# A change to a kernel

A Trainium2 kernel in raw Bass. Each change is traced through the code before it is run; then its result is given, and at the end why.

## The inputs

From the reference program:

~~~python
D_MODEL = 1024
BATCH = 1
SEQ = 512
DEPTH = 2
HEAD_DIM = 64
PLE_DIM = 256
GRID_W = 64
ROPE_THETA = 10000.0
RMS_EPS = 1e-6
D_FF = 2816
A_HEADS = 12
A_KV_HEADS = 4
A_GROUP = A_HEADS // A_KV_HEADS
A_RADIUS = 128
B_PAIRS = ((128, 1), (512, 4), (2048, 16))
B_SLOTS = 4
B_HEADS = B_SLOTS * len(B_PAIRS)
C_HEADS = D_MODEL // HEAD_DIM
NA_KH = 8
NA_KW = 16
A_Q = A_HEADS * HEAD_DIM
A_KV = A_KV_HEADS * HEAD_DIM
B_W = B_HEADS * HEAD_DIM
AB_IN = A_Q + 2 * A_KV + 3 * B_W
AB_OUT = A_Q + B_SLOTS * HEAD_DIM
C_IN = 3 * C_HEADS * HEAD_DIM
C_OUT = C_HEADS * HEAD_DIM
N_EVEN = (DEPTH + 1) // 2
N_ODD = DEPTH // 2
NEG_INF = -1e30
DEPTH_2 = 1
EPS = 1e-6
D_MIX = D_MODEL
HG_HEADS = 4
HG_DK = 128
HG_DV = 128
HG_WIDTH = HG_HEADS * HG_DV
HG_CHUNK = 64
NSA_HEADS = 8
NSA_KV_GROUPS = 2
NSA_HD = 64
NSA_WIDTH = NSA_HEADS * NSA_HD
NSA_KV = NSA_KV_GROUPS * NSA_HD
CMP_BLOCK = 32
CMP_STRIDE = 16
CMP_HIDDEN = 256
SEL_BLOCK = 64
N_SEL = 16
WINDOW = 512
Q_BLOCK = 128
TOP_K = 8
def setup_inputs(seed=0):
    out = dict(first_inputs(seed))
    for name, value in second_inputs(seed + 1).items():
        if name != "x":
            out[name + "_2"] = value
    return out
def setup_inputs(seed=0):
    import zlib
    import numpy as np
    out = dict(_drawn_inputs(seed))
    spreads = {}
    factors = {'sink_a': 56.32,
     'norm1_g_2': 2.969,
     'hg_norm_g_2': 16.467,
     'cmp_pos_k_2': 8.0,
     'cmp_b1_k_2': 60.97,
     'cmp_pos_v_2': 14.085,
     'cmp_b1_v_2': 64.0,
     'final_g_2': 7.93,
     'norm2_g_2': 4.7,
     'router_bias_2': 3.366}
    for name, (base, spread) in spreads.items():
        noise = np.random.default_rng([zlib.crc32(name.encode()), seed]).standard_normal(out[name].shape)
        drawn = base * np.exp(spread * noise) if base else spread * noise
        out[name] = __import__('jax').numpy.asarray(drawn.astype(out[name].dtype))
    for name, factor in factors.items():
        out[name] = (out[name] * factor).astype(out[name].dtype)
    return out
~~~

## The kernel

This version passes the check below. Parts that the changes do not touch are left out, as marked.

~~~python
from contextlib import ExitStack, contextmanager
import numpy as np
import concourse.bass as bass
from concourse import mybir
ALU = mybir.AluOpType
ACT = mybir.ActivationFunctionType
AX = mybir.AxisListType
F32 = mybir.dt.float32
F32R = mybir.dt.float32r
I32 = mybir.dt.int32
BF16 = mybir.dt.bfloat16
P = 128
# ... lines 13 to 71 left out
PART_AT = {n: KD * k for k, n in enumerate(PARTS)}
# ... lines 73 to 97 left out
def block_kernel(nc, dr, out, stop_at=None):
    with ExitStack() as ctx:
# ... lines 100 to 133 left out
        ps_t = ctx.enter_context(nc.psum_tensor("ps", [P, 8 * T], F32))
# ... lines 135 to 141 left out
        ps = tiles(ps_t[:, :], T)
# ... lines 143 to 212 left out
        def plan_ab():
# ... lines 214 to 217 left out
            for p in range(6):
                for t in range(TT):
                    lo, hi = max(t - 1, 0), min(t + 2, TT)
                    n, a, b = (hi - lo) * P, (lo - t + 1) * P, 2 * (len(units) % 2)
                    units.append(dict(
# ... lines 223 to 228 left out
                        pair=p, t=t))
            for p in range(2):
                for t in range(TT):
                    tk = slice(t * P, t * P + P)
                    c0 = [[256 + (4 * g + 2 * p + hf) * HD for g in range(3)] for hf in range(2)]
                    units.append(dict(
# ... lines 235 to 242 left out
                        pair=6 + p, t=t))
            return units
        C_LO = [0, 64, 192, 256]
        def plan_c():
# ... lines 247 to 249 left out
            for p in range(8):
                for t in range(TT):
                    lo, b = C_LO[t], 2 * (len(units) % 2)
                    slot = len(units) // 2 % 3
                    units.append(dict(
# ... lines 255 to 261 left out
                        pair=p, t=t))
# ... lines 263 to 274 left out
        def plan_n():
# ... lines 276 to 280 left out
            for p in range(4):
                for t in range(TT):
                    n, tk = (t + 1) * P, slice(t * P, t * P + P)
                    units.append(dict(
                        mms=[(2 * g + hf, n, qr[rows[hf], p, tk], kk[rows[hf], g, 0:n]) for g in range(2) for hf in range(2)],
                        mask=mask[:, N_MASK + 384 - t * P:N_MASK + 512], n=n, pair=p, t=t, first=t == 0, last=t == TT - 1,
# ... lines 287 to 292 left out
        fo = {n: sem(f"fo_{n}") for n in ("sc_ready", "sc_read", "exps", "pt_ready", "pts_act", "pts_dve", "pv", "out", "rden", "rden_wide")}
        at = pairs = 0
# ... lines 295 to 299 left out
        for name, units in (("ab", plan_ab()), ("c", plan_c())):
            step = 1 if name == "ab" else 2
            for j in range(len(units) + step):
                if j < len(units):
# ... lines 304 to 306 left out
                    un["pieces"] = [(*piece("dve" if (j % 2 == 1 if n == 4 else k == 1) else "act"), 4 * k, min(4 * k + 4, n))
                                    for k in range((n + 3) // 4)]
                if j >= step and units[j - step]["last"]:
                    units[j - step]["spread"] = piece("act")
            FOLDED[name] = dict(units=units, at=at, pairs=pairs, qkv=sem(f"{name}_qkv"))
            at += len(units)
            pairs += units[-1]["pair"] + 1
        att = {n: sem(f"att_{n}") for n in ("mask_in", "qkv", "sc_ready", "sc_read", "exps", "probs", "pt_ready", "pts", "pv", "out",
                                            "c_ready", "c_less", "c_exp", "c_probs")}
        n_units, C_AT, turns_n = plan_n(), 3, 0
        for j, un in enumerate(n_units):
            un["pieces"] = list(range(turns_n, turns_n + un["t"] + 1))
# ... lines 319 to 323 left out
        spread_at = [un["spread"][0] for f in FOLDED.values() for un in f["units"] if un["last"]]
# ... lines 325 to 345 left out
        hg = {n: sem(f"hg_{n}") for n in ("mask_in", "row", "lbe", "decay", "qk", "mul", "rect", "x_near", "x_far", "x_sb", "pv",
                                          "o_sq", "o_sum", "o_std", "o_gain", "o_out", "q", "k")}
        cm = {n: sem(f"cm_{n}") for n in ("blk", "step")}
        rt = {n: sem(f"rt_{n}") for n in ("lg_sig",)}
        moe = {n: sem(f"moe_{n}") for n in ("sil_hid", "dn_in")}
        tab = {n: sem(f"tab_{n}") for n in (
# ... lines 352 to 356 left out
            "pairs",
# ... lines 358 to 395 left out
        row = {(t, 0): sh_tok[:, t, :] for t in range(TT)}
# ... lines 397 to 404 left out
        before, iota_t = mask[:, 0:P], mask[:, P:P + T]
# ... lines 406 to 449 left out
        def each_unit(eng, phase, part, work=None, lead=None, beside=0, hook=None):
            n = BASE[phase][1]
            step = 6 if phase.startswith("down") else 2
# ... lines 453 to 456 left out
            def turn(i, last):
                for j in range(step):
                    if lead is not None and isinstance(i, int) and j == 1:
                        lead()
                    if not last or j + 2 < step:
                        part(phase, i, step, j + 2, floats((j + 2) % step))
                    if work is not None:
                        work(i, j)
            turns = n // step if ahead else n // step - 1
# ... lines 466 to 485 left out
            if not ahead:
                turn(n // step - 1, True)
        @block.sync
        def _(sp):
# ... lines 490 to 538 left out
            for st in STAGES:
# ... lines 540 to 556 left out
                elif st == "mix_1":
# ... lines 558 to 574 left out
                    for n in range(3, 16):
                        sp.wait_ge(fo["sc_read"], 2 * (FOLDED["c"]["at"] + 2 * (n - 2)))
# ... lines 577 to 682 left out
        def _(pe):
# ... lines 684 to 694 left out
            def keep_clock(bank, n, add=False):
                z = zeros[:, :].bitcast(BF16)
                for _ in range(n):
                    nc.tensor.matmul(ps[:, bank, 0:2 * P], z[:, 0:P], z[:, 0:2 * P], start=not add, stop=not add)
# ... lines 699 to 754 left out
            def dense(phase, operand):
                wh, wl = ([tiles(w[s], P) for s in range(2)] for w in (w_hi, w_lo))
                at = PART_AT[operand]
                def product(s, w, x, k, start=False, stop=False):
                    return nc.tensor.matmul(ps[:, s, :], w[s][:, k, :], x[:, k, :], start=start, stop=stop)
                def upper_x(s, k):
                    pe.wait_ge(x_hi_ready, at + k + 1)
                    product(s, wh, x_hi, k, start=(k == 0))
                    product(s, wl, x_hi, k)
                def lower_x(s, k):
                    pe.wait_ge(x_ready, at + k + 1)
# ... lines 766 to 825 left out
                if operand == "ffn1_0":
                    spread_factor(operand)
                    keep_clock(4, 26)
# ... lines 829 to 893 left out
                            last = three(ps[:, 2 + m, :], wh[:, f - f0, :], wl[:, f - f0, :], hid_hi[:, f, :], hid_lo[:, f, :],
                                         f == 0, f == NF - 1)
                        last.then_inc(units_done, 1)
            def folded(name):
                a = FOLDED[name]
                units, at, evacuated = a["units"], a["at"], {"act": fo["pts_act"], "dve": fo["pts_dve"]}
                v = f"v_{name}"
                pe.wait_ge(evac_done, u(v) + 2 + CHUNKS[v][-1]["first"])
                keep_clock(4 * (len(CHUNKS[v]) % 2 == 0), 12 if name == "ab" else 24)
                pe.wait_ge(a["qkv"], 1)
                def bank_free(k):
                    if k >= 2:
                        eng, n = owner[k - 2]
                        pe.wait_ge(evacuated[eng], n)
                def scores(i):
                    un = units[i]
                    if i > un["before"]:
                        pe.wait_ge(fo["sc_read"], 2 * (at + i - un["before"]))
                    for b, c, n, q, kk in un["mms"]:
                        last = nc.tensor.matmul(ps[:, b, c:c + n], q, kk, start=True, stop=True)
                    last.then_inc(fo["sc_ready"], 1)
                def turn(j):
                    un = units[j]
                    pe.wait_ge(fo["exps"], 2 * (at + j + 1))
                    for k, _, _, c0, c1 in un["pieces"]:
                        bank_free(k)
                        for c in range(c0, c1):
                            hf, at_s, _ = un["chunks"][c]
                            last = nc.tensor.transpose(ps[:, 4 + k % 2, (c - c0) * P:(c - c0) * P + P],
                                                       scores_of(name, j, hf)[:, at_s:at_s + P], eye[:, :])
                        last.then_inc(fo["pt_ready"], 1)
                def values(j):
                    un = units[j]
                    n = a["pairs"] + un["pair"]
                    for _, eng, m, _, _ in un["pieces"]:
                        pe.wait_ge(evacuated[eng], m)
                    if un["first"] and n >= 2:
                        pe.wait_ge(fo["out"], n - 1)
                    if j in (1, len(units) // 2 + 1) and name == "c":
                        pe.wait_ge(v_shifted[j // (len(units) // 2)], 32)
                    nk = len(un["chunks"])
                    for c, (hf, _, v) in enumerate(un["chunks"]):
# ... lines 936 to 943 stand in the diff
                            last = nc.tensor.transpose(ps[:, 4 + k % 2, t * P:t * P + P], rden_wide[n % 2][:, t * P:t * P + P], eye[:, :])
                        last.then_inc(fo["pt_ready"], 1)
                step = 1 if name == "ab" else 2
                late = 3 if name == "ab" else 4
                for i in range(0, len(units) + late, step):
                    if i < len(units):
                        for j in range(i, i + step):
                            scores(j)
                    if i == 0 and name == "ab":
                        keep_clock(7, 12)
                    if 2 <= i <= len(units) + 1:
# ... lines 955 to 962 stand in the diff
                if hd == 0:
                    pe.wait_ge(hg["x_sb"], 2)
                else:
                    pe.wait_ge(hg["o_std"], hd)
                if hd == 2:
                    pe.wait_ge(att["qkv"], 1)
                for t in range(TT):
                    last = nc.tensor.matmul(hg_sum[hd][:, t:t + 1], sq[:, hd % 2, t * P:t * P + P], ones[:, 0:1], start=True, stop=True)
                last.then_inc(hg["o_sum"], 1)
            def head_rows(hd):
                pe.wait_ge(factor, FACTOR_AT[f"head{hd}"] + 1)
                if hd in (1, 2):
                    pe.wait_ge(hg["o_out"], hd)
                token_rows(7 if hd == 3 else 6, hg_inv[hd]).then_inc(factor, 1)
            def gated():
                units = n_units
                pe.wait_ge(att["qkv"], 1)
                pe.wait_ge(hg["x_sb"], 8)
                def turn(k, srcs):
                    if k >= 2:
                        pe.wait_ge(att["pts"], k - 1)
                    for c, src in enumerate(srcs):
                        last = nc.tensor.transpose(ps[:, 4 + k % 2, c * P:c * P + P], src, eye[:, :])
                    last.then_inc(att["pt_ready"], 1)
                for i in range(len(units) + 3):
                    if i < len(units):
                        for k, (b, n, q, kk) in enumerate(units[i]["mms"]):
                            if i > 0:
                                pe.wait_ge(att["sc_read"], 4 * i + k - 3)
                            nc.tensor.matmul(ps[:, b, 0:n], q, kk, start=True, stop=True).then_inc(att["sc_ready"], 1)
                    if i == 0:
                        head_sum(3)
                        head_rows(2)
                    if i == 1:
                        pe.wait_ge(hg["o_std"], 4)
                        pe.wait_ge(hg["o_out"], 3)
                        for un in units:
                            for hf, q, kk, c in un["cmp"]:
                                last = nc.tensor.matmul(ps[:, 6 + hf, c:c + 32], q, kk, start=True, stop=True)
                        last.then_inc(att["c_ready"], 1)
                    if i == 2:
                        pe.wait_ge(att["c_less"], 1)
                        head_rows(3)
# ... lines 1006 to 1014 stand in the diff
                        if j == C_AT:
                            pe.wait_ge(att["c_probs"], 1)
                            for hf in range(2):
                                turn(c_pieces[hf], [c_p[:, T * hf + p * P:T * hf + p * P + P] for p in range(4)])
                    if i >= 3:
                        j = i - 3
                        un = units[j]
                        pe.wait_ge(att["pts"], un["pieces"][-1] + 1)
                        if un["first"] and un["pair"] >= 2:
                            pe.wait_ge(att["out"], un["pair"] - 1)
                        elif un["first"]:
                            pe.wait_ge(*((att["c_less"], 1) if un["pair"] == 0 else (hg["o_out"], 4)))
                        if un["last"] and un["pair"] == 0:
                            pe.wait_ge(att["pts"], c_pieces[-1] + 1)
                        b = 6 + un["pair"] % 2
                        for c, (hf, _, v) in enumerate(un["chunks"]):
                            last = nc.tensor.matmul(ps[64 * hf:64 * hf + 64, b, un["t"] * P:un["t"] * P + P], v,
                                                    n_pt[j % 2][:, c * P:c * P + P], start=(un["first"] and c < 2), stop=False)
                        if un["last"]:
                            for t in range(TT):
                                for hf in range(2):
                                    a = T * hf + un["pair"] * P
                                    last = nc.tensor.matmul(ps[64 * hf:64 * hf + 64, b, t * P:t * P + P], vcmp[:, 2 * t + hf, :],
                                                            c_pt[:, a:a + P], start=False, stop=(t == TT - 1))
                        last.then_inc(att["pv"], 1)
            def hgrn():
                q, v = tiles(big[:, R_HQ:R_HF], T), tiles(big[:, R_VI:R_VSW], T)
                def bank_waits(i):
                    if i == 0:
                        pe.wait_ge(evac_done, u("tok_2") + 2 + CHUNKS["tok_2"][0]["units"])
                    elif i == 16:
                        pe.wait_ge(evac_done, u("tok_2") + 2 + 8)
                    elif i % 16 >= 2:
                        r, hd = hg_step(i - 2)
                        if r < 5:
                            pe.wait_ge(hg["mul"], 10 * (hd // 2) + 2 * r + hd % 2 + 1)
                        else:
                            pe.wait_ge(hg["rect"], 6 * (hd // 2) + 2 * (r - 5) + hd % 2 + 1)
                def scores(i):
                    r, hd = hg_step(i)
                    bank_waits(i)
# ... lines 1056 to 1063 left out
                            last = nc.tensor.matmul(o[:, c], hg_kw[:, hd, c], (hg_qw if r else q)[:, hd, c], start=True, stop=True)
                        else:
                            half = 1 << (r - 1)
                            for a in range(0, P, 2 * half):
                                ks, qs = (slice(t * P + a + d, t * P + a + d + half) for d in (0, half))
                                last = nc.tensor.matmul(o[a:a + half, qs], hg_kw[:, hd, ks], hg_qw[:, hd, qs], start=True, stop=True)
                    last.then_inc(hg["qk"], 1)
                def near(hd):
                    pe.wait_ge(hg["q"], hg_at(7, hd))
                    pe.wait_ge(hg["k"], hg_at(7, hd))
                    if hd == 0:
                        pe.wait_ge(evac_done, u("tok_2") + 2 + 8)
                    elif hd == 2:
                        pe.wait_ge(hg["o_std"], 2)
                    for n, a in enumerate((0, 2)):
                        c = 256 * (hd % 2) + n * P
                        last = nc.tensor.matmul(ps[:, 3, c:c + P], hg_kw[:, hd, a * P:a * P + P], hg_qw[:, hd, a * P + P:a * P + 2 * P],
                                                start=True, stop=True)
                    last.then_inc(hg["x_near"], 1)
                def far(hd):
                    pe.wait_ge(hg["q"], hg_at(8, hd))
                    pe.wait_ge(hg["k"], hg_at(8, hd))
                    if hd == 3:
                        pe.wait_ge(hg["rect"], 11)
                    elif hd >= 1:
                        pe.wait_ge(hg["x_sb"], hd + 2)
                    for a in range(2):
                        last = nc.tensor.matmul(ps[:, 0 if hd == 3 else 2, 256 * a:256 * a + 256], hg_kw[:, hd, a * P:a * P + P],
                                                hg_qw[:, hd, 256:512], start=True, stop=True)
                    last.then_inc(hg["x_far"], 1)
                def values(hd):
                    pe.wait_ge(hg["mul"], 10 * (hd // 2) + 8 + hd % 2 + 1)
                    pe.wait_ge(hg["rect"], 6 * (hd // 2) + 4 + hd % 2 + 1)
                    if hd >= 2:
                        pe.wait_ge(hg["o_out"], hd - 1)
                    for b in range(TT):
                        nc.tensor.matmul(ps[:, 4 + hd % 2, b * P:b * P + P], v[:, b, hd * P:hd * P + P], hg_scores[hd][:, b, :],
                                         start=(b == 0), stop=False)
                def far_values(hd):
                    pe.wait_ge(hg["x_sb"], 4 * (hd // 2) + 3 + hd % 2)
                    for a, (c, w) in enumerate(((0, 384), (384, 256), (640, 128))):
                        last = nc.tensor.matmul(ps[:, 4 + hd % 2, T - w:T], v[:, a, hd * P:hd * P + P], hg_far[hd % 2][:, c:c + w],
# ... lines 1106 to 1111 stand in the diff
                        compress_step(2 * i + 1)
                    elif i == 16:
                        near(0)
                    elif i == 17:
                        near(1)
                    elif i == 18:
                        values(0)
                    elif i == 19:
                        far(0)
                    elif i == 20:
                        values(1)
                    elif i == 21:
                        far_values(0)
                    elif i == 22:
                        far(1)
                    elif i == 23:
                        head_sum(0)
                    elif i == 24:
                        far_values(1)
                    elif i == 25:
                        head_rows(0)
                    elif i == 26:
                        head_sum(1)
                    elif i == 27:
# ... lines 1136 to 1141 stand in the diff
                far(2)
                values(3)
                far(3)
                far_values(2)
                far_values(3)
                head_sum(2)
            def compress_step(n):
                U, kv, q, l = u("cmp"), n // 16, n // 4 % 4, n % 4
                if n == 0:
                    pe.wait_ge(evac_done, u("tok_2") + 2 + CHUNKS["tok_2"][0]["units"])
                if n % 16 == 0:
                    pe.wait_ge(cm["blk"], kv + 1)
                if l == 0:
                    pe.wait_ge(loaded[q % 2], 16 * ((U + 4 * kv + q) // 2 + 1))
                w = tiles(tiles(stage[q % 2], 256)[:, l, :], P)
                for j in range(2):
                    c = (2 * kv + j) * 62
                    last = nc.tensor.matmul(ps[:, 7, c:c + 62], w[:, j, :], cm_blk[kv][4 * q + l],
                                            start=(n % 16 == 0 and j == 0), stop=(n % 16 == 15 and j == 1))
                if l == 3:
                    last.then_inc(units_done, 1)
            def compressed_heads():
                pe.wait_ge(cm["step"], 3)
                for kv in range(2):
                    w2 = tiles(col("w2k" if kv == 0 else "w2v"), HD)
                    hb = cm_x[:, kv * 124:kv * 124 + 124].rearrange("p (j n) -> p j n", j=2)
                    for g in range(2):
                        for j in range(2):
                            if kv == 0:
                                last = nc.tensor.matmul(ps[64 * g:64 * g + 64, 7, 256:256 + N_CMP], w2[:, j, :], hb[:, j, g * 31:g * 31 + 31],
                                                        start=(j == 0), stop=(j == 1))
                                continue
                            for r in range(0, P, 32):
                                last = nc.tensor.matmul(ps[r:r + N_CMP, 7, 320 + g * HD:320 + g * HD + HD],
                                                        hb[:, j, g * 31:g * 31 + 31], w2[:, j, :],
                                                        start=(j == 0), stop=(j == 1))
                last.then_inc(cm["step"], 1)
            def router():
                for k in range(KD):
                    pe.wait_ge(x_hi_ready, PART_AT["norm2"] + k + 1)
                    r = slice(N_EXP * (k % 2), N_EXP * (k % 2 + 1))
# ... lines 1183 to 1237 left out
            def fill_table(t):
                pe.wait_ge(tab["pairs"], t + 1)
# ... lines 1240 to 1271 left out
            def routed():
                more_n = pe.value_load(n_more[0:1, 0:1], min_val=MIN_BLOCKS // 2 - 2, max_val=MAX_BLOCKS // 2 - 2)
                pe.sem_inc(bk["dn"], 1)
                pe.sem_inc(bk["oev"], 2)
                gate_up(0, 0, range(1))
                turn_tokens(1, 1, 16)
                gate_up(0, 0, range(1, 2))
                turn_hidden(0, 0)
                def down(s, i, last=False):
                    pe.wait_ge(bk["hts"], i * 2 + (s + 1))
                    pe.wait_ge(raw_parted[2], i * 2 + (s + 1))
                    pe.wait_ge(bk["oev"], i * 2 + (s + 1))
                    wh, wl = (tiles(last_hi, D), tiles(last_lo, D)) if last else (tiles(raw_hi[2], D), tiles(raw_lo[2], D))
                    for n in range(2):
                        for j in range(2):
                            c = slice(n * T, (n + 1) * T)
                            done = three(ps[:, 4 + 2 * s + n, :], hid_t_hi[s][:, j, :], hid_t_lo[s][:, j, :],
                                         wh[:, j, c], wl[:, j, c], j == 0, j == 1)
                    done.then_inc(bk["dn"], 1)
                with pe.Fori(0, more_n + 1) as i:
                    for s in range(2):
                        turn_tokens(s, i * 2 + (s + 2), i * 16 + 32)
                        gate_up(1 - s, i * 2 + (s + 1))
                        down(s, i)
                        turn_hidden(1 - s, i * 2 + (s + 1))
                gate_up(1, more_n * 2 + 3)
                down(0, more_n + 1)
                turn_hidden(1, more_n * 2 + 3)
                pe.wait_ge(bk["xt"], more_n * 2 + 4)
                pe.wait_ge(moe["dn_in"], 32)
                shared_down(0, True)
                down(1, more_n + 1, last=True)
                def add(t, k):
                    for c in range(2):
                        done = nc.tensor.matmul(ps[:, 2 * t + c, :], eye_w[4 * t + PE_ROWS.index(k)], row[t, k][:, c * T:(c + 1) * T],
                                                start=(k == 2 and t > 0), stop=(k == 7))
                    return done
                pe.wait_ge(row_in[2], 64)
                for t in range(TT):
                    if t % 2 == 0:
                        pe.wait_ge(tab["scaled"], t // 2 + 1)
                    if t >= 2:
                        pe.wait_ge(bk["oev"], more_n * 2 + (3 + t))
# ... lines 1315 to 1320 stand in the diff
                    pe.wait_ge(row_in[t], 64 + 32)
                    for k in LATE:
                        last = add(t, k)
                    last.then_inc(fin["mm"], 1)
            def expert_gu(U, j, ks=range(KD)):
                s = j % 2
                pe.wait_ge(loaded[s], 16 * ((U + j) // 2 + 1))
                w = tiles(stage[s], P)
                for k in ks:
                    last = nc.tensor.matmul(ps[:, j if j < 2 else j + 2, :], w[:, k, :], xn[:, k, :], start=(k == 0), stop=(k == KD - 1))
                if k == KD - 1:
                    last.then_inc(units_done, 1)
            for st in STAGES:
                if st.startswith("ffn"):
                    ffn(st)
                elif st.startswith("ple"):
                    l = st[-1]
                    dense(f"pg_{l}", st)
                    pe.wait_ge(p_step, int(l) * 7 + 1)
                    U = u(f"pp_{l}")
                    pe.wait_ge(evac_done, U + 2)
                    for s in range(2):
                        pe.wait_ge(parted, CUT[f"pp_{l}"] + s + 1)
                        wh, wl = tiles(w_hi[s], T), tiles(w_lo[s], T)
                        for m in range(4):
                            for k in range(2):
                                c, t = slice(m * P, m * P + P), slice(k * T, k * T + T)
                                last = three(ps[:, 4 * s + m, :], wh[:, k, c], wl[:, k, c], p_hi[:, t], p_lo[:, t],
                                             k == 0, k == 1)
                            last.then_inc(units_done if m == 3 else p_step, 1)
                elif st == "mix_0":
                    pe.wait_ge(consts_in, 48)
                    dense("in_ab", st)
                    spread_rstd(st, 0)
                    token_major("v_ab")
                    folded("ab")
                    dense("out_ab", "out_ab")
                elif st == "mix_1":
                    dense("in_c", st)
                    spread_rstd(st, 0)
                    token_major("v_c")
                    folded("c")
                    dense("out_c", "out_c")
# ... lines 1364 to 1369 stand in the diff
                    token_major("tok_2")
                    hgrn()
                    gated()
                    spread_factor("first")
                    dense("out_2", "out_2")
                elif st == "moe":
                    token_major_h()
                    rows_of_gains()
                    router()
                    token_major_tokens()
                    U = u("shared")
                    pe.wait_ge(evac_done, U + 2)
                    pe.wait_ge(tab["tok_sb"], 2 + TT - 1)
                    expert_gu(U, 0, range(4))
                    ranks()
                    expert_gu(U, 0, range(4, KD))
                    turn_blocks()
                    expert_gu(U, 1)
                    fill_table(0)
                    pe.wait_ge(tab["tok_sb"], 2 + TT)
                    expert_gu(U, 2, range(4))
                    fill_table(1)
                    fill_table(2)
                    fill_table(3)
                    expert_gu(U, 2, range(4, KD))
                    expert_gu(U, 3, range(6))
                    pe.wait_ge(moe["sil_hid"], 1)
                    turn_tokens(0, None, 16)
                    expert_gu(U, 3, range(6, KD))
                    routed()
        @block.scalar
        def _(act):
            link = Chain(act, act_own)
            act.dma_start(cols[:, 0:FIRST], dr["cols"][:, 0:FIRST]).then_inc(cols_in, 16)
            act.wait_ge(set_up, 1)
            def upper(phase, turn, step, j, n=UNIT):
                U = BASE[phase][0] + j
                s = U % 2
                act.wait_ge(loaded[s], turn * (8 * step) + 16 * (U // 2 + 1))
                if U >= 2:
                    act.wait_ge(units_done, turn * step + (U - 1))
                nc.scalar.activation(w_hi[s][:, 0:n], stage[s][:, 0:n], ACT.Copy).then_inc(upper_done, 1)
# ... lines 1412 to 1491 left out
            def folded(name):
                a = FOLDED[name]
                units, at = a["units"], a["at"]
                for i in range(len(units) + 4):
                    if i >= 4 and units[i - 4]["last"]:
                        n = a["pairs"] + units[i - 4]["pair"]
                        k = units[i - 4]["spread"][0]
                        act.wait_ge(fo["pt_ready"], k + 1)
                        if n > 0:
                            act.wait_ge(fo["out"], n)
                        nc.scalar.activation(r_sb, ps[:, 4 + k % 2, :], ACT.Copy).then_inc(fo["pts_act"], 1)
                    if 2 <= i <= len(units) + 1:
                        j = i - 2
                        for k, eng, _, c0, c1 in units[j]["pieces"]:
                            if eng == "act":
                                act.wait_ge(fo["pt_ready"], k + 1)
                                if j >= PT_SLOTS[name]:
                                    act.wait_ge(fo["pv"], at + j + 1 - PT_SLOTS[name])
                                nc.scalar.activation(turned_of(name, j)[:, c0 * P:c1 * P], ps[:, 4 + k % 2, 0:(c1 - c0) * P], ACT.Copy
                                                     ).then_inc(fo["pts_act"], 1)
                    if i < len(units):
                        un = units[i]
                        n = a["pairs"] + un["pair"]
                        negm, den = negm_p[un["pair"] % 2], den_p[un["pair"] % 2]
                        for hf in range(2):
                            k = 4 * hf + un["t"]
                            act.wait_ge(fo["sc_read"], 2 * (at + i) + hf + 1)
                            if hf == 0 and un["first"] and n >= 2:
                                act.wait_ge(fo["rden"], n - 1)
                            width = sum(m[2] for m in un["masks"][hf])
                            p = scores_of(name, i, hf)[:, 0:width]
                            nc.scalar.activation(p, p, ACT.Exp, scale=-1.0, bias=negm[:, k:k + 1], accum_out=den[:, k:k + 1]
                                                 ).then_inc(fo["exps"], 1)
                        if un["last"] and un["sinks"] is not None:
                            if un["pair"] > 0:
                                act.wait_ge(fo["rden"], n)
# ... lines 1528 to 1532 left out
            def gated():
# ... lines 1534 to 1537 left out
                for i in range(len(units) + 2):
                    if i >= 2:
                        j = i - 2
                        if j >= 2:
                            act.wait_ge(att["pv"], j - 1)
                        for m, k in enumerate(units[j]["pieces"]):
# ... lines 1544 to 1547 left out
                    if i < len(units):
# ... lines 1549 to 1551 left out
                        for g in range(2):
                            for hf in range(2):
                                k = 2 * g + hf
                                act.wait_ge(att["sc_read"], 4 * i + k + 1)
# ... lines 1556 to 1571 left out
            def sigmoids():
# ... lines 1573 to 1575 left out
                act.wait_ge(cm["step"], 1)
                nc.scalar.activation(cm_t, cm_t, ACT.Sigmoid, scale=GELU_C).then_inc(cm["step"], 1)
            def hgrn():
# ... lines 1579 to 1588 left out
                def near(hd):
                    act.wait_ge(hg["x_near"], 2 * (hd // 2) + 2)
                    if hd >= 2:
                        act.wait_ge(hg["pv"], hd - 1)
# ... lines 1593 to 1597 left out
                def squares(hd):
                    act.wait_ge(hg["pv"], hd + 1)
# ... lines 1600 to 1632 left out
            for st in STAGES:
# ... lines 1634 to 1667 left out
                elif st == "mix_0":
# ... lines 1669 to 1673 left out
                    for k in range(KD):
                        operand(k, fo["out"], k + 1)
                    weights("out_ab", lead=lambda: second_operand("0") if stop_at != st else None)
                elif st == "mix_1":
# ... lines 1678 to 1681 left out
                    for k in range(KD):
                        operand(k, fo["out"], FOLDED["c"]["pairs"] + k + 1)
# ... lines 1684 to 1805 left out
        def _(pool):
# ... lines 1807 to 1811 left out
            def lower(phase, turn, step, j, n=UNIT):
                s = j % 2
                pool.wait_ge(upper_done, turn * step + (CUT[phase] + j + 1))
# ... lines 1815 to 1841 left out
            def folded(name):
                a = FOLDED[name]
                for un in a["units"]:
                    if un["last"]:
                        n = a["pairs"] + un["pair"]
                        pool.wait_ge(fo["rden"], n + 1)
                        r = rden_p[un["pair"] % 2].rearrange("p (h t) -> p t h", h=2)
                        nc.gpsimd.tensor_copy(rden_wide[n % 2].rearrange("p (t h c) -> p t h c", t=TT, h=2),
                                              r[:, :, :, None].to_broadcast([P, TT, 2, HD])).then_inc(fo["rden_wide"], 1)
            for j in range(2):
                lower(ORDER[0], 0, 2, j)
            for st in STAGES:
# ... lines 1854 to 1872 left out
                else:
# ... lines 1874 to 1876 left out
                    pool.wait_ge(tab["pairs"], 1)
# ... lines 1878 to 1894 left out
                    def scatter(s, at):
                        nc.gpsimd.indirect_dma_start(
                            out=dr["slots"].rearrange("t p k n -> (t p k) n"),
                            out_offset=bass.IndirectOffsetOnAxis(ap=idx[:, at, 1:2], axis=0),
# ... lines 1899 to 1926 left out
        def _(dve):
# ... lines 1928 to 2103 left out
                    dve.sem_inc(evac_done, ch["units"])
            def folded(name):
                a = FOLDED[name]
                units, at = a["units"], a["at"]
# ... lines 2108 to 2110 left out
                for i in range(len(units) + 5):
                    if i < len(units):
                        un = units[i]
                        negm = negm_p[un["pair"] % 2]
                        dve.wait_ge(fo["sc_ready"], at + i + 1)
                        if i >= S_SLOTS[name]:
                            dve.wait_ge(fo["pt_ready"], units[i - S_SLOTS[name]]["pieces"][-1][0] + 1)
                        if name == "c" and i % 2 == 0:
                            dve.wait_ge(c_bias_in[un["bias"] % 3], 16 * (un["bias"] // 3 + 1))
                        parts = len(un["masks"][0])
                        for g in range(parts):
                            for hf in range(2):
                                b, c, n, add, at_s = un["masks"][hf][g]
                                k = 4 * hf + un["t"]
                                nm = negm[:, k:k + 1]
                                least = (nm if g else 3e38 if un["sinks"] is None
                                         else nsink[:, un["sinks"][hf]:un["sinks"][hf] + 1])
                                last = nc.vector.tensor_tensor_reduce(
                                    out=scores_of(name, i, hf)[:, at_s:at_s + n], in0=ps[:, b, c:c + n], in1=add,
                                    scale=-1.0, scalar=least, op0=ALU.add, op1=ALU.min, accum_out=nm)
                                if g == parts - 1:
                                    last.then_inc(fo["sc_read"], 1)
                            if g < parts - 1:
                                link(last)
                    if 2 <= i <= len(units) + 1:
                        j = i - 2
                        for k, eng, _, c0, c1 in units[j]["pieces"]:
                            if eng == "dve":
                                dve.wait_ge(fo["pt_ready"], k + 1)
                                if j >= PT_SLOTS[name]:
                                    dve.wait_ge(fo["pv"], at + j + 1 - PT_SLOTS[name])
                                nc.vector.tensor_copy(turned_of(name, j)[:, c0 * P:c1 * P], ps[:, 4 + k % 2, 0:(c1 - c0) * P]
                                                      ).then_inc(fo["pts_dve"], 1)
                    if 1 <= i <= len(units) and units[i - 1]["last"]:
                        un = units[i - 1]
                        n = a["pairs"] + un["pair"]
                        den = den_p[un["pair"] % 2]
                        dve.wait_ge(fo["exps"], 2 * (at + i))
                        if n >= 2:
                            dve.wait_ge(fo["pt_ready"], spread_at[n - 2] + 1)
                        if un["sinks"] is not None:
                            dve.wait_ge(es_ready, un["pair"] + 1)
                            link(nc.vector.tensor_tensor(den, den, es_p, ALU.add))
                        nc.vector.reciprocal(rden_p[un["pair"] % 2], den).then_inc(fo["rden"], 1)
# ... lines 2155 to 2160 stand in the diff
                            m = by_column(m)
                        elif un["pair"] >= 6:
                            o, rd = (x.rearrange("p (t i) -> p t i", t=4) for x in (o, rd))
                            m = by_class(m)
                        nc.vector.tensor_tensor(m, o, rd, ALU.mult).then_inc(fo["out"], 1)
            def gated():
                units = n_units
                c32 = lambda ap: ap.rearrange("p (n c) -> p n c", c=32)
                def compressed(step):
                    if step == 0:
                        dve.wait_ge(att["c_ready"], 1)
                        ok = mask[:, None, N_MASK + 512:N_MASK + 640].to_broadcast([P, 4, P])
                        for hf in range(2):
                            ins = nc.vector.tensor_tensor(tiles(c_p[:, T * hf:T * hf + T], P), tiles(ps[:, 6 + hf, :], P), ok, ALU.add)
                        ins.then_inc(att["c_less"], 1)
                    elif step == 1:
                        dve.wait_ge(att["c_less"], 1)
                        link(nc.vector.tensor_reduce(c_max, c32(c_p), AX.X, ALU.max))
                        nc.vector.tensor_tensor(c32(c_p), c32(c_p), c_max[:, :, None].to_broadcast([P, 32, 32]), ALU.subtract
                                                ).then_inc(att["c_less"], 1)
                    elif step == 2:
                        dve.wait_ge(att["c_exp"], 1)
                        link(nc.vector.tensor_reduce(c_den, c32(c_p), AX.X, ALU.add))
                        link(nc.vector.reciprocal(c_fac, c_den))
                        f = c_fac.rearrange("p (h k t) -> p h k t", h=2, k=4)
                        gt = gates.rearrange("p t (h k g) -> p h k t g", h=2, k=4)
                        for hf in range(2):
                            ins = nc.vector.tensor_tensor(f[:, hf], f[:, hf], gt[:, hf, :, :, 0], ALU.mult)
                        link(ins)
                    elif step == 3:
                        nc.vector.tensor_tensor(c32(c_p), c32(c_p), c_fac[:, :, None].to_broadcast([P, 32, 32]), ALU.mult
                                                ).then_inc(att["c_probs"], 1)
                for i in range(len(units) + 4):
                    if i < len(units):
                        un = units[i]
                        if i >= 3:
                            dve.wait_ge(att["pt_ready"], units[i - 3]["pieces"][-1] + 1)
                        for g in range(2):
                            if i == 0 and g == 1:
                                hgrn_head_out(2)
                                hgrn_inverse(3)
                            for hf in range(2):
                                k, n = 2 * g + hf, un["n"]
                                dve.wait_ge(att["sc_ready"], 4 * i + k + 1)
                                nc.vector.tensor_tensor_reduce(
                                    out=n_s[i % 3][:, T * k:T * k + n], in0=ps[:, k, 0:n], in1=un["mask"], scale=-1.0, scalar=3e38,
                                    op0=ALU.add, op1=ALU.min, accum_out=n_neg[i % 2][:, k:k + 1]).then_inc(att["sc_read"], 1)
                    if i == 2:
                        hgrn_head_out(3)
                    for step in {1: (0,), 3: (1,), 4: (2, 3)}.get(i, ()):
                        compressed(step)
                    if 1 <= i <= len(units):
# ... lines 2213 to 2216 left out
                        gt = gates[:, un["t"], :].rearrange("p (h c) -> p h c", h=2)[:, :, 3 * un["pair"] + 1:3 * un["pair"] + 3]
# ... lines 2218 to 2223 left out
                    if i >= 4 and units[i - 4]["last"]:
                        un = units[i - 4]
                        dve.wait_ge(att["pv"], i - 3)
                        nc.vector.tensor_copy(mixed[:, 4 + un["pair"], :], ps[:, 6 + un["pair"] % 2, :]).then_inc(att["out"], 1)
# ... lines 2228 to 2243 left out
            def compress_gelu():
# ... lines 2245 to 2252 left out
                nc.vector.tensor_tensor(cm_t, cm_t, cm_x, ALU.mult).then_inc(cm["step"], 1)
                nc.vector.memset(kcmp, 0.0)
                link(nc.vector.memset(big[:, R_VCMP:R_VCMP + 8 * HD], 0.0))
            def compress_hidden():
                dve.wait_ge(cm["step"], 2)
                nc.vector.tensor_tensor(cm_x, cm_x, cm_t, ALU.mult).then_inc(cm["step"], 1)
            def compress_heads():
                dve.wait_ge(cm["step"], 4)
# ... lines 2261 to 2411 left out
            def tables():
# ... lines 2413 to 2447 left out
                for t in range(TT):
# ... lines 2449 to 2455 left out
                    ins.then_inc(tab["pairs"], 1)
# ... lines 2457 to 2690 left out
def _constants():
# ... lines 2692 to 2696 left out
    step = 4 * (ki - qi)
    mask_ab = np.concatenate(
        [where(np.abs(near) <= 128)] + [where(np.abs(step + d) <= 64) for d in range(-3, 4)]
        + [where(np.abs(step) <= 256), where((np.abs(step) <= 1024) & (step % 16 == 0))], axis=1)
# ... lines 2701 to 2806 left out
~~~

## The check

Each version is built for the chip and then run in the instruction-level simulator with its race detector on. The run must end, and the outputs must be finite and agree with the reference within bounds. A version can fail by a data race, a semaphore race, a deadlock, NaN or inf, wrong values, a read of memory that it has not written, or a refusal by the build. The simulator fills memory that was never written with NaN and refuses most reads of bytes that still belong to an earlier tile.

## Change 1, to the kernel above

~~~diff
--- before.py
+++ after.py
@@ -936,8 +936,10 @@
                         last = nc.tensor.matmul(ps[64 * hf:64 * hf + 64, 6 + un["pair"] % 2, un["t"] * P:un["t"] * P + P], v,
                                                 turned_of(name, j)[:, c * P:c * P + P], start=(c < 2), stop=(c >= nk - 2))
                     last.then_inc(fo["pv"], 1)
+                def spread(j):
+                    un = units[j]
                     if un["last"]:
-                        k = un["spread"][0]
+                        n, k = a["pairs"] + un["pair"], un["spread"][0]
                         pe.wait_ge(fo["rden_wide"], n + 1)
                         bank_free(k)
                         for t in range(TT):
@@ -955,8 +957,10 @@
                         for j in range(i - 2, i - 2 + step):
                             turn(j)
                     if i >= late:
+                        spread(i - late + step - 1)
                         for j in range(i - late, i - late + step):
                             values(j)
+                keep_clock(2, 8)
                 pe.wait_ge(evacuated["act"], units[-1]["spread"][2])
             def head_sum(hd):
                 pe.wait_ge(hg["o_sq"], hd + 1)
@@ -1006,9 +1010,13 @@
                     if 2 <= i <= len(units) + 1:
                         j = i - 2
                         un = units[j]
-                        if j == 2:
+                        if j == 0:
+                            keep_clock(4, 10)
+                        elif j in (2, 3):
                             pe.wait_ge(att["pts"], un["pieces"][0] - 1)
-                            keep_clock(4 + un["pieces"][0] % 2, 24)
+                            keep_clock(4 + un["pieces"][0] % 2, 24 if j == 2 else 10)
+                        elif j >= len(units) - 2:
+                            keep_clock(0, 10)
                         pe.wait_ge(att["probs"], j + 1)
                         for m, k in enumerate(un["pieces"]):
                             turn(k, [n_s[j % 3][:, a:a + P] for _, a, _ in un["chunks"][4 * m:4 * m + 4]])
@@ -1106,6 +1114,8 @@
                                                 start=False, stop=(a == 2))
                     last.then_inc(hg["pv"], 1)
                 for i in range(32):
+                    if i in (29, 30):
+                        keep_clock(2, 4)
                     scores(i)
                     if i < 16:
                         compress_step(2 * i)
@@ -1136,6 +1146,7 @@
                         compressed_heads()
                     elif i == 28:
                         head_rows(1)
+                keep_clock(2, 8)
                 near(2)
                 near(3)
                 values(2)
@@ -1315,6 +1326,7 @@
                     add(t, 2).then_inc(fin["part"], 1)
                 shared_down(1, False)
                 shared_down(2, False)
+                keep_clock(0, 36, add=True)
                 for t in range(TT):
                     if t == 3:
                         shared_down(t, False)
@@ -1364,6 +1376,7 @@
                 elif st == "mix_2":
                     pe.wait_ge(evac_done, u("in_2") + 1)
                     weighted_sum()
+                    keep_clock(4, 14)
                     spread_factor("norm1")
                     dense("in_2", "norm1")
                     norm_sum("first")
@@ -2155,6 +2168,7 @@
                     if i >= 5 and units[i - 5]["last"]:
                         un = units[i - 5]
                         dve.wait_ge(fo["pts_act"], un["spread"][2])
+                        dve.wait_ge(fo["pv"], at + i - 4)
                         o, rd, m = ps[:, 6 + un["pair"] % 2, :], r_sb, mixed[:, un["pair"], :]
                         if name == "c":
                             o, rd = (x.rearrange("p (c r) -> p c r", r=8) for x in (o, rd))
~~~

### Trace

1. Hunks in order.
   - (a) `folded`, PE: the reciprocal transposes leave `values(j)` for a new `spread(j)`, touching banks 4/5, `rden_wide` and `pt_ready`.
   - (b) `folded`: `spread(i - late + step - 1)` is issued before `values`, and `keep_clock(2, 8)` follows the loop (bank 2).
   - (c) `gated`: new filler at j=0 (bank 4), j=3 (bank 4 or 5) and j >= len-2 (bank 0).
   - (d) `hgrn`: filler on bank 2 at i=29 and 30.
   - (e) `hgrn`: filler on bank 2 after the loop.
   - (f) `routed`: `keep_clock(0, 36, add=True)`, bank 0.
   - (g) `mix_2`: `keep_clock(4, 14)`, bank 4.
   - (h) `folded`, DVE: an extra wait `fo["pv"], at + i - 4`.

2. Does `spread` still reach every last unit, in piece order? For ab, step=1 and late=3, so iteration i calls spread(i-3) after turn(i-2). The planner gives `units[j - step]["spread"]` after the pieces of unit j, so spread(j-1) follows turn(j), which agrees. For c, step=2 and late=4: at even i the turns are i-2 and i-1, then spread(i-3). Last units have t=3, which is odd, and i-3 is odd, so each is met (i=6 gives unit 3). The plan puts spread(j-2) after unit j=i-1. The `pt_ready` numbering therefore stands, and `n` is rebuilt inside `spread`.

3. Can the earlier `spread` wait on something only `values` supplies? Its `rden_wide` needs `rden`, which DVE gives at its loop x+1 from `exps` of unit x; PE issued those scores earlier. `bank_free(k)` needs the evacuation of owner[k-2].
   - In c that is the piece of unit x+1, whose copy waits `fo["pv"], at + j + 1 - PT_SLOTS[name]`. PE has finished values up to x-2 there, so pv is at+x-1, and at+x+2-PT_SLOTS is met if PT_SLOTS["c"] is at least 3.
   - The line defining `PT_SLOTS` is left out, so this stays undetermined; no verdict rests on it.

4. Can DVE now multiply bank 6 or 7 before its sums end? Formerly the spread transposes came after the value matmuls, so `pts_act` covered them; now it does not. The new wait in (h) asks for pv >= at+i-4. Unit i-5 is the (i-4)th unit of its phase and `last.then_inc(fo["pv"], 1)` fires once per unit, so the count is exact. The reorder is covered by that line.

5. `keep_clock(2, 8)` after `folded`: do unread scores lie in bank 2? Each `turn(j)` waits `fo["exps"], 2 * (at + j + 1)`, and the exponentials wait on `sc_read` of both halves. After the last turn every score bank has been read. No reader of the filler is shown, and the printed `dense` product opens with `start=(k == 0)`.

6. `gated`, j=0 (i=2): bank 4 last held head 2 of `hgrn`. PE at i=1 waits `hg["o_out"], 3`, which covers heads 0 to 2, and `head_sum(2)` earlier waited on `o_sq` 3. No piece has used the bank yet. The filler is ordered.

7. `gated`, j=2 and 3: unit t has t+1 pieces, so units 0 to 3 own [0], [1,2], [3,4,5], [6..9]. At j=3, k=6 names bank 4 and the wait is pts >= 5, so pieces 0 to 4 are out; piece 4 was the bank's previous user. The wait is the one `turn(6)` makes anyway. Could it block? The last of those pieces, 3 and 4, belong to unit 2, whose copy needs pv >= 1, given by values(0) at i=3, while this is i=5. It can be met.

8. `gated`, j >= len-2: `plan_n` runs 4 pairs by TT=4, so len=16 and the new branch runs at j=14 (i=16) and j=15 (i=17). Bank 0 holds scores: `mms` uses bank `2 * g + hf`, so k=0 of unit 15 goes to `ps[:, 0, 0:512]` (t=3, n=512). PE issues that at i=15. DVE reads it at its loop i=15 with `in0=ps[:, k, 0:n]`, raising `sc_read` to 61. The question is whether PE knows `sc_read` >= 61 before the filler writes `ps[:, 0, 0:256]` at i=16.
   - Scores of unit 15 wait `4 * i + k - 3`, from 57 to 60: those are reads of unit 14. No scores are issued at i=16, so no `sc_read` wait follows.
   - At i=15 the turn of unit 13 waits probs >= 14. DVE's loop treats unit i's scores first and then, under `1 <= i <= len(units)`, the preceding unit; unit 13's probabilities thus belong to DVE loop 14, before unit 15's scores are read. The lines carrying the `probs` increment are left out, but unit 13's probabilities need nothing from unit 15.
   - The turn's `pts` waits concern pieces no later than unit 13's, and values(12) waits for unit 12's pieces and `att["out"]` >= 2 (pair 1, unit 7). ScalarE copies pieces of unit 12 in its loop 14, ahead of unit 14's exponentials. None of these reaches unit 15's reads.
   - At i=16 the branch calls `keep_clock(0, 10)` before `pe.wait_ge(att["probs"], j + 1)`, and `keep_clock`'s printed body has no wait.

9. So PE writes zeros over columns 0 to 255 of bank 0 while DVE's read of unit 15, head slot 0, has nothing ordering it first. The Trainium skill's page on PSUM says TensorE and VectorE on one bank and quadrant at once is a collision, not arbitrated, with colliding reads returning wrong data. With `start=True` the filler overwrites, so a late DVE read would also see zeros for scores. At j=15 the case differs: probs >= 15 was awaited at i=16, and unit 14's probabilities come in DVE loop 15 behind unit 15's scores, so that second call appears ordered.

10. `hgrn` filler on bank 2: far(1) at i=22 wrote it, and far_values(1) at i=24 waits x_sb >= 4, its evacuation. far(2) comes after the filler and starts fresh. The bank choice in `scores` is left out, though its i-2 waits suggest two alternating banks.

11. `routed`: `add=True` gives start=False with zero operands, so bank 0 gains only zero inside an open sum; the `shared_down` body is left out. In `mix_2` the bank written by `weighted_sum` is left out too, so nothing is claimed there.

12. Ranking: the access in step 8 is unordered on every schedule, since no semaphore chain joins DVE's read of unit 15's bank 0 to the filler at i=16. Wrong scores are a possible consequence, depending on timing. The forecast is a reported data race on PSUM bank 0, between the PE filler and DVE's `tensor_tensor_reduce`.

Verdict before the run: it fails with a data race (chance of passing: 5 in 100).

### Result

The version failed with a data race.

~~~text
PsumBankConflict: PSUM bank conflict (core 0): PE WRITE(ps) and the earlier DVE READ(ps) both use PSUM bank 0, partitions 0-31, and nothing orders them: the earlier instruction is DVE instruction #1687 and engine PE is only synchronized with DVE instructions through #1686.
Prior Instruction I-13313 : DVE TENSOR_TENSOR_REDUCE_ADD_MIN wait:S[att_sc_ready]>=61 out=[dt.float32@xn_buf_set:[[4096, 128], [1, 512]], dt.float32@small_set+4:[[512, 128], [1, 1]]] in=[dt.float32@ps_set:[[4096, 128], [1, 512]], dt.float32@mask_set+1024:[[3072, 128], [1, 512]], 300000000000000000000000000000000000000, -1] isa_opcode=174 verify=True op_name=TENSOR_TENSOR_REDUCE_ADD_MIN rd1_en=True subdim=0 shape=CustomDveShape.TTSS imm2=0.0 row=1 perf_max=0 stateful=False 
Current Instruction I-6985 :  PE Matmult out=[dt.float32@ps_set:[[4096, 128], [1, 256]]] in=[dt.bfloat16@zeros_set:[[256, 128], [1, 256]], dt.bfloat16@zeros_set:[[256, 128], [1, 128]]] start_tensor_calc=True stop_tensor_calc=True tile_size=(128, 128) tile_position=(0, 0) 
~~~

## Why change 1 failed

Another version passed the same check. Against the failing version:

~~~diff
--- before.py
+++ after.py
@@ -1015,8 +1015,9 @@
                         elif j in (2, 3):
                             pe.wait_ge(att["pts"], un["pieces"][0] - 1)
                             keep_clock(4 + un["pieces"][0] % 2, 24 if j == 2 else 10)
-                        elif j >= len(units) - 2:
-                            keep_clock(0, 10)
+                        elif j == len(units) - 1:
+                            pe.wait_ge(att["sc_read"], 4 * len(units))
+                            keep_clock(0, 20)
                         pe.wait_ge(att["probs"], j + 1)
                         for m, k in enumerate(un["pieces"]):
                             turn(k, [n_s[j % 3][:, a:a + P] for _, a, _ in un["chunks"][4 * m:4 * m + 4]])
~~~

At `i == 16` in `gated`, `j` is 14 and `len(units)` is 16, so `elif j >= len(units) - 2:` issues `keep_clock(0, 10)`. Its matmuls write `ps[:, 0, 0:256]`. At `i == 15`, PE put unit 15's slot 0 scores (`n` = 512) into bank 0. DVE reads them after `att["sc_ready"]` reaches 4·15+0+1 = 61, the wait printed for I-13313.

PE's `sc_read` waits at `i == 15` are `4 * i + k - 3` = 57 to 60, which end at unit 14's reads. Its turn of unit 13 there waits for `probs` 14, and no scores are issued at `i == 16`. The filler also precedes `pe.wait_ge(att["probs"], j + 1)`. PE is therefore ordered only through DVE #1686, while the read is #1687. #1686 is likely the end of unit 13's work; the message does not name it.

The repair drops the `j == 14` call. At `j == 15` it waits for `4 * len(units)` = 64, the count after unit 15's fourth read, before writing. That orders every score read and is a cure.

The deciding rule is the message's and the skill's: two engines on one PSUM bank and quadrant must be ordered. The PSUM page says the hardware does not arbitrate, raises an error and returns wrong data to colliding readers. A chip is thus exposed whenever the two overlap; no chip run is shown.

The trace in hindsight. The forecast was right. Steps 8 and 9 decided it: the 57 to 60 waits stop short of 61, and the filler stands before the `probs` wait. The message confirms bank 0, the write of 256 columns and the read of 512. Its 61 is that read's `sc_ready` wait, which marks it as unit 15's slot 0; the 61 of step 8 is the `sc_read` count after the read.

Recounting steps 2, 4, 7 and 8 gives the same numbers. 

Step 3 rested on the left-out `PT_SLOTS`, and steps 10 and 11 on left-out bodies. The other version, which differs only in this branch, passed, so under the simulator those doubts close. Step 8's placing of the `probs` increment in DVE's loop was inferred from left-out lines; #1686 standing just before #1687 fits it. No second fault was named.

To carry over. When filler matmuls are added to a PSUM bank near the end of a pipelined loop, check that PE has waited for the other engine's last read of that bank: the usual wait may sit with the next score write, which the final trips no longer issue.
